# A change to a kernel

A Trainium2 kernel in Tile for eight cores. Each change is traced through the code before it is run; then its result is given, and at the end why.

## The inputs

From the reference program:

~~~python
D_MODEL = 1024
BATCH = 1
SEQ = 1024
DEPTH = 2
GRID_W = 64
ATTN_Q_HEADS = 8
ATTN_KV_HEADS = 2
ATTN_HEAD_DIM = 64
ATTN_WIDTH = ATTN_Q_HEADS * ATTN_HEAD_DIM
ATTN_KV_WIDTH = ATTN_KV_HEADS * ATTN_HEAD_DIM
Q_BLOCK = 128
RET_HEADS = 4
RET_HEAD_DIM = 128
RET_WIDTH = RET_HEADS * RET_HEAD_DIM
RET_CHUNK = 128
N_BRANCHES = 2
ROPE_THETA = 10000.0
EPS = 1e-6
IN_SPLITS = (ATTN_WIDTH, ATTN_KV_WIDTH, ATTN_KV_WIDTH, ATTN_WIDTH,
             RET_WIDTH, RET_WIDTH, RET_WIDTH, RET_WIDTH, N_BRANCHES * D_MODEL)
D_IN = sum(IN_SPLITS)
kernel_name = "hybrid_gqa_retention_gated_encoder"
_drawn_inputs = setup_float32
def setup_float32(seed: int = 0) -> dict:
    key = jax.random.key(0)
    ks = jax.random.split(key, 14)
    f32 = jnp.float32
    x = jax.random.normal(ks[0], (BATCH, SEQ, D_MODEL), f32)
    norm_g = 1.0 + 0.02 * jax.random.normal(ks[1], (DEPTH, D_MODEL), f32)
    w_in = jax.random.normal(ks[2], (DEPTH, D_MODEL, D_IN), f32) * D_MODEL ** -0.5
    attn_q_norm = 1.0 + 0.02 * jax.random.normal(ks[3], (DEPTH, ATTN_HEAD_DIM), f32)
    attn_k_norm = 1.0 + 0.02 * jax.random.normal(ks[4], (DEPTH, ATTN_HEAD_DIM), f32)
    base_logit = jnp.log(2.0 ** (5.0 + jnp.arange(RET_HEADS, dtype=f32)) - 1.0)
    ret_decay_fwd = base_logit[None] + 0.1 * jax.random.normal(ks[5], (DEPTH, RET_HEADS), f32)
    ret_decay_bwd = base_logit[None] + 0.1 * jax.random.normal(ks[6], (DEPTH, RET_HEADS), f32)
    ret_gn_w = 1.0 + 0.02 * jax.random.normal(ks[7], (DEPTH, RET_WIDTH), f32)
    w_branch_attn = jax.random.normal(ks[8], (DEPTH, ATTN_WIDTH, D_MODEL), f32) * ATTN_WIDTH ** -0.5
    w_branch_ret = jax.random.normal(ks[9], (DEPTH, RET_WIDTH, D_MODEL), f32) * RET_WIDTH ** -0.5
    w_out = jax.random.normal(ks[10], (DEPTH, D_MODEL, D_MODEL), f32) * D_MODEL ** -0.5
    final_norm_g = 1.0 + 0.02 * jax.random.normal(ks[11], (D_MODEL,), f32)
    return {"x": x, "norm_g": norm_g, "w_in": w_in, "attn_q_norm": attn_q_norm,
            "attn_k_norm": attn_k_norm, "ret_decay_fwd": ret_decay_fwd,
            "ret_decay_bwd": ret_decay_bwd, "ret_gn_w": ret_gn_w,
            "w_branch_attn": w_branch_attn, "w_branch_ret": w_branch_ret,
            "w_out": w_out, "final_norm_g": final_norm_g}
def setup_float32(seed=0):
    import zlib
    import numpy as np
    out = dict(_drawn_inputs(seed))
    spreads = {}
    factors = {'norm_g': 2.789,
     'attn_q_norm': 8.0,
     'attn_k_norm': 8.0,
     'ret_gn_w': 6.353,
     'final_norm_g': 2.831}
    for name, (base, spread) in spreads.items():
        noise = np.random.default_rng([zlib.crc32(name.encode()), seed]).standard_normal(out[name].shape)
        drawn = base * np.exp(spread * noise) if base else spread * noise
        out[name] = __import__('jax').numpy.asarray(drawn.astype(out[name].dtype))
    for name, factor in factors.items():
        out[name] = (out[name] * factor).astype(out[name].dtype)
    return out
def setup_inputs():
    return {k: jnp.asarray(v).astype(jnp.bfloat16) for k, v in setup_float32(0).items()}
~~~

## The kernel

This version passes the check below. Parts that the changes do not touch are left out, as marked.

~~~python
import numpy as np
from concourse import mybir, bass
from concourse.masks import make_identity
from concourse.libnrt import PhysicalAddress, get_dma_mask_from_physical, logical_to_physical_core_id
F32 = mybir.dt.float32
F16 = mybir.dt.float16
BF16 = mybir.dt.bfloat16
ALU = mybir.AluOpType
ACT = mybir.ActivationFunctionType
AX = mybir.AxisListType
P = 128
NR = 8
EPS = 1e-6
GROUP = [list(range(NR))]
QA, KA, VA, GA, QR, KR, VR, GR, GM = 0, 512, 640, 768, 1280, 1792, 2304, 2816, 3328
OFF_K, OFF_V, OFF_KR, OFF_VR, PAY = 0, 256, 388, 900, 1412
# ... lines 17 to 27 left out
        parts.append(np.stack([c, c], axis=2).reshape(1024, hd))
        parts.append(np.stack([-sn, sn], axis=2).reshape(1024, hd))
    return np.concatenate(parts, axis=1).astype(np.float16)
def kernel(tc, ins, outs):
    nc = tc.nc
    V, S, G, T = nc.vector, nc.scalar, nc.gpsimd, nc.tensor
    pid = nc.sync.partition_id()
    par = pid % 2
# ... lines 36 to 39 left out
    def after(d, ins_):
        tc.add_manual_dep(d.ins, ins_.ins.name,
                          mybir.DependencyInfo(mybir.DependencyClass.Sync, mybir.DependencyReason.DATA),
                          reason="load after exchange")
    def ld(out, in_, depth=2):
        d = nc.sync.dma_start(out=out, in_=in_)
        if len(dma_log) >= depth:
            tc.add_manual_dep(d.ins, dma_log[-depth].ins.name,
# ... lines 48 to 62 left out
    ):
        def t1k(shape, name):
            return tp.tile(shape, F16, name=name, tag="t1k", bufs=15)
        def t2k(shape, dt, name):
            return tp.tile(shape, dt, name=name, tag="t2k", bufs=3)
        rope = cp.tile([P, 2, 384], F16, name="rope")
        rk = cp.tile([P, 1], F32, name="rk")
        gn_rows = cp.tile([16, P], BF16, name="gn_rows")
        qkw = cp.tile([P, 2, 2, 64], BF16, name="qkw")
        dec = cp.tile([P, 2, 8], BF16, name="dec")
        gnw = cp.tile([P, 2, 512], BF16, name="gnw")
        fng = cp.tile([P, 1024], BF16, name="fng")
        xb = [sp.tile([P, 1024], BF16, name=f"xb{m}", tag=("tgL", "tgs")[m]) for m in range(2)]
        nc.sync.dma_start(out=xb[0][:], in_=ins["x"][0, bass.ds(par * P, P), :])
        nc.sync.dma_start(out=xb[1][:], in_=ins["x"][0, bass.ds((1 - par) * P, P), :])
        nc.scalar.dma_start(out=dec[:, 0, :], in_=ins["ret_decay_fwd"].rearrange("l h -> (l h)").partition_broadcast(P))
# ... lines 79 to 84 stand in the diff
            v = src.rearrange("(k p) c -> p k c", p=P)
            o = 0
            for c, n in cols:
                ld(t[:, :, o:o + n], v[:, :, bass.ds(c, n)], depth)
                o += n
            return t
        def load_layer(l):
# ... lines 92 to 110 stand in the diff
                v = src.rearrange("(k p) c -> p k c", p=P)
                for j, c in ((0, par * 512), (1, (1 - par) * 512)):
                    dd = ld(t[:, j], v[:, :, bass.ds(c, 512)])
# ... lines 114 to 116 left out
                d[nm] = t
            for j, c in ((0, par * 512), (1, (1 - par) * 512)):
                t = wp.tile([P, 4, 1024], BF16, name="wt", tag="w")
# ... lines 120 to 128 stand in the diff
        identb = cp.tile([16, 16], BF16, name="identb")
        mhalf = cp.tile([P, 8], F32, name="mhalf")
        kscale = cp.tile([P, 1], F32, name="kscale")
        wz = cp.tile([P, 512], F16, name="wz")
        V.memset(wz[:], 0.0)
        V.memset(mhalf[:], -0.5)
        V.memset(kscale[:], float(np.log(P ** -0.5)))
        iot = sp.tile([P, 8, P], F32, name="iot", tag="AT", bufs=2)
        G.iota(iot[:], pattern=[[-P, 8], [1, P]], base=0, channel_multiplier=-1, allow_small_or_imprecise_dtypes=True)
        make_identity(nc, ident32[:])
        pay = [cp.tile([P, PAY], F16, name=f"pay{l}") for l in range(2)]
        every = cp.tile([P, NR, PAY], F16, name="every")
        qT = cp.tile([65, 8, P], F16, name="qT")
# ... lines 142 to 148 stand in the diff
            G.memset(pay[l][:, OFF_K:OFF_K + 256], 0.0)
            G.memset(pay[l][64:65, OFF_K:OFF_K + 256], 1.0)
            G.memset(pay[l][:, OFF_V:OFF_V + 132], 2.0)
        def keep_warm(n):
            ps = po_.tile([P, 512], F32, name="pso")
            for _ in range(n):
                T.matmul(ps[:], lhsT=wz[:, 0:P], rhs=wz[:], start=True, stop=True)
        junk1 = cp.tile([P, 1], F32, name="junk1")
        lg = cp.tile([P, 16], F32, name="lg")
        l1 = cp.tile([P, 16], F32, name="l1")
        nlg = cp.tile([P, 16], F32, name="nlg")
        gT = cp.tile([P, 16], F32, name="gT")
        dpos = cp.tile([P, 8, P], F16, name="dpos")
        dneg = cp.tile([P, 8, P], F16, name="dneg")
        dm = cp.tile([P, 2, 4, 2, 2, P], F16, name="dm")
        atab = cp.tile([P, 2, 2, 2, 2, 64], F16, name="atab")
        x = cp.tile([P, 1024], F32, name="x")
        x16 = cp.tile([P, 1024], F16, name="x16")
        ssx = cp.tile([P, 2, 2], F32, name="ssx")
        def make_atab(l, t):
            sc = 0.125 if t == 0 else 1.0
            w_ = qkw[:, t, l, :]
            wv = w_.rearrange("p (a f j) -> p a f j", a=2, f=2)
            for m in range(2):
                V.scalar_tensor_tensor(atab[:, l, t, m, 0, :], rope[:, m, 0:64], sc, w_, ALU.mult, ALU.mult)
                sv = rope[:, m, 64:128].rearrange("p (a f j) -> p a f j", a=2, f=2)
                ov = atab[:, l, t, m, 1, :].rearrange("p (a f j) -> p a f j", a=2, f=2)
                for f in range(2):
                    V.scalar_tensor_tensor(ov[:, :, f, :], sv[:, :, f, :], sc, wv[:, :, 1 - f, :], ALU.mult, ALU.mult)
        def rstd_x(l):
            ms = tp.tile([P, 8], F32, name="ms", bufs=4)
            r = tp.tile([P, 8], F32, name="rs", bufs=4)
# ... lines 181 to 199 stand in the diff
            V.tensor_scalar(ms[:, 0:n], ss, inv, EPS, ALU.mult, ALU.add)
            with tc.high_priority():
                G.tensor_tensor(r[:, 0:n], ms[:, 0:n], mhalf[:, 0:n], ALU.pow)
            return r
        def rope_rot(dst, t, tabc, tabs, nh, hd):
            a = t1k([P, 512], "ra")
            b = t1k([P, 512], "rb")
            n = nh * hd
            q = hd // 4
            av = a[:, 0:n].rearrange("p (h d) -> p h d", h=nh)
            tv = t.rearrange("p (h d) -> p h d", h=nh)
            V.tensor_tensor(av, tv, tabc.unsqueeze(1).to_broadcast([P, nh, hd]), ALU.mult)
# ... lines 212 to 214 left out
            for f in range(2):
                V.tensor_tensor(
                    b5[:, :, :, f, :], t5[:, :, :, 1 - f, :],
                    s4[:, :, f, :].unsqueeze(1).to_broadcast([P, nh, 2, q]), ALU.mult)
            V.tensor_tensor(dst, a[:, 0:n], b[:, 0:n], ALU.add)
        def sumsq(src, ss_col, eng):
            junk = t2k([P, 1024], F16, "junk")
            n = src.shape[-1]
            if eng == "act":
# ... lines 224 to 240 stand in the diff
                r = lg_ % 8
                pd = logical_to_physical_core_id(lg_ - r + (r ^ 1), arm.node_id_4, trn_type="TRN2")
                yield r % 2, arm.pa, PhysicalAddress.from_phys(pd)
        def fused_pair(cc, sem, moves):
            for p_, me, peer in each_arm():
                ts = []
                for k, (dst, src0, src1) in enumerate(moves):
                    n = 8 // len(moves)
                    m0 = ((1 << n) - 1) << (k * n)
                    ts.append(bass.RemoteDMATransfer(
                        dma_engine_mask=m0, src=src0, dst=bass.Dst(dst(p_), rid=me.rid, pnc=me.pnc, write_sem=sem.sem)))
                    ts.append(bass.RemoteDMATransfer(
                        dma_engine_mask=m0 << 8, src=src1, dst=bass.Dst(dst(p_), rid=peer.rid, pnc=peer.pnc, write_sem=sem.sem)))
                cc.remote_dma_fused(ts)
        def to_peer(cc, sem, dst, src):
            for p_, me, peer in each_arm():
                cc.remote_dma(dst, src, remote_sem=sem, pid=peer.pnc, routing_id=peer.rid, dma_engine_mask=0xffff)
        dflat = dec[:].rearrange("p a b -> p (a b)")
        V.tensor_scalar(l1[:], dflat, -1.0, None, ALU.mult)
        V.tensor_tensor(l1[:], l1[:], dflat, ALU.min)
        S.activation(l1[:], l1[:], ACT.Exp)
        S.activation(l1[:], l1[:], ACT.Ln, bias=1.0)
# ... lines 263 to 310 stand in the diff
                ugs = sp.tile([P, 2, 512], F16, name="ugs", tag="mT")
                qro, qrr, kr_ = [None] * 2, [None] * 2, [None] * 2
                def sq_red(z, nh):
                    n = nh * 64
                    sq = t2k([P, 512], F32, "sq")
                    S.activation(sq[:, 0:n].rearrange("p (h d) -> p h d", h=nh), z, ACT.Square)
                    ss = tp.tile([P, 8], F32, name="ss", bufs=4)
                    return sq, ss
                def red_ms(sq, ss, nh):
                    V.tensor_reduce(ss[:, 0:nh], sq[:, 0:nh * 64].rearrange("p (h d) -> p h d", h=nh), AX.X, ALU.add)
# ... lines 321 to 327 stand in the diff
                    qrr[m] = t1k([P, 256], "krr")
                    rope_rot(qn[:], zq[:, 256:512], atab[:, l, 0, m, 0, :], atab[:, l, 0, m, 1, :], 4, 64)
                    rope_rot(qrr[m][:], zq[:, 0:256], rope[:, m, 128:256], rope[:, m, 256:384], 2, P)
                    return qn
                def q_scale(m, qn, rs):
                    qro[m] = t1k([P, 256], "qro")
                    V.tensor_tensor(
                        qro[m][:].rearrange("p (h d) -> p h d", h=4), qn[:].rearrange("p (h d) -> p h d", h=4),
                        rs[:, 0:4].unsqueeze(2).to_broadcast([P, 4, 64]), ALU.mult)
                def q_T(m):
                    pt = pb.tile([P, 6, P], F16, name="psb")
                    for h in range(4):
                        T.transpose(pt[0:64, 2 + h, :], qro[m][:, h * 64:(h + 1) * 64], ident[:])
                    for h in range(2):
                        T.transpose(pt[:, h, :], qrr[m][:, h * P:(h + 1) * P], ident[:])
                    V.tensor_copy(out=qsT[:, m], in_=pt[0:64, 2:6, :])
# ... lines 344 to 351 stand in the diff
                    rope_rot(kr_[m][:], zr[:], rope[:, m, 128:256], rope[:, m, 256:384], 2, P)
                def kr_T():
                    pt = pb.tile([P, 2, 2, P], F16, name="psb")
                    for m in range(2):
                        for h in range(2):
                            T.transpose(pt[:, m, h, :], kr_[m][:, h * P:(h + 1) * P], ident[:])
# ... lines 358 to 371 stand in the diff
                def k_rope():
                    kn = t1k([P, 2, 64], "kn")
# ... lines 374 to 403 stand in the diff
                        T.transpose(pt[0:64, m, :], kro[:, m], ident[:])
                    S.copy(py[0:64, OFF_K:OFF_K + 256].rearrange("p (m c) -> p m c", m=2), pt[0:64, 0:2, :])
# ... lines 406 to 431 stand in the diff
                    fused_pair(cc, cc.sems[1], [
                        (lambda p_: qT[0:64, p_ * 4:p_ * 4 + 4, :], qsT[:, 0], qsT[:, 1]),
                        (lambda p_: qrT[:, p_ * 2:p_ * 2 + 2, :], qsR[:, 0], qsR[:, 1])])
                zr1 = kr_copy(1, r1_)
                kr_rope(1, zr1)
# ... lines 437 to 443 stand in the diff
                cc.wait_inc(cc.sems[0], inca, acquire=[every[:, :, 0:OFF_KR]])
                cc.wait_inc(cc.sems[1], 16, acquire=[qT[:], qrT[:]])
# ... lines 446 to 450 left out
                goT = sp.tile([P, 8, P], F16, name="goT", tag="goT")
                goa = sp.tile([P, 512], F16, name="goa")
                tgL = sp.tile([P, 2, 512], F16, name="tgL", tag="tgL")
                tgs = sp.tile([P, 2, 512], F16, name="tgs", tag="tgs")
                def qk1(g, h):
                    ps = pa.tile([P, 2, 512], F32, name="psa")
# ... lines 457 to 460 left out
                def nm_T(g):
                    pt = pb.tile([P, 4, P], F16, name="psb")
                    for h in range(4):
                        T.transpose(pt[0:65, h, :], nmz[:, g * 4 + h, :], ident[:])
                    V.tensor_copy(out=qT[64:65, g * 4:g * 4 + 4, :], in_=pt[64:65])
                PT = [None, None]
                def qk2(g, bs):
                    if PT[g] is None:
                        PT[g] = sp.tile([P, 4, 2, 4, P], F16, name="PT", tag="PT", bufs=2)
                    for b in bs:
                        j, m = b // 2, b % 2
                        ps = pf.tile([P, 512], F32, name="psf")
                        o = OFF_K + m * P
                        T.matmul(ps[:], lhsT=ev[0:65, 2 * j + g, o:o + P],
# ... lines 475 to 481 stand in the diff
                                o = OFF_V + m * 66
                                T.matmul(poa[:, h, :], lhsT=PT[g][:, j, m, h, :], rhs=ev[:, 2 * j + g, o:o + 65],
                                         start=(j == 0 and m == 0), stop=(j == 3 and m == 1))
                    return poa
                def av_out(g, poa):
                    rec = tp.tile([P, 4, 1], F32, name="rec")
# ... lines 488 to 495 stand in the diff
                        T.transpose(pt[:, k, :], goa[:, g * 256 + k * P:g * 256 + (k + 1) * P], ident[:])
                    S.copy(goT[:, g * 2:g * 2 + 2, :], pt[:])
                ATs = [None, None]
                def ret_s(s, jj):
                    if ATs[s] is None:
                        ATs[s] = sp.tile([P, 4, 2, 2, P], F16, name="AT", tag="AT", bufs=2)
                    pr = pa.tile([P, 2, 2, 2, P], F32, name="psa")
                    for j2 in range(2):
                        j = jj * 2 + j2
                        for m in range(2):
                            for hh in range(2):
                                o = OFF_KR + (m * 2 + hh) * P
                                T.matmul(pr[:, j2, m, hh, :], lhsT=ev[:, 2 * j + s, o:o + P], rhs=qrT[:, s * 2 + hh, :],
                                         start=True, stop=True)
                    return pr
                def ret_m(s, jj, pr):
                    V.tensor_tensor(ATs[s][:, jj * 2:jj * 2 + 2], pr[:], dm[:, s, jj * 2:jj * 2 + 2], ALU.mult)
                def ret_av(s, por):
                    for hh in range(2):
                        for j in range(4):
                            for m in range(2):
                                o = OFF_VR + m * 256 + hh * P
# ... lines 518 to 542 stand in the diff
                zmm("gm1", 1, 0, 512, ps[:], range(0, 2))
                qk2(0, (0, 1))
                qk1(1, 1)
                zmm("gm1", 1, 0, 512, ps[:], range(2, 4))
                qk2(0, (2, 3))
                qk1(1, 2)
                zmm("gm1", 1, 0, 512, ps[:], range(4, 6))
                qk2(0, (4, 5))
                qk1(1, 3)
                zmm("gm1", 1, 0, 512, ps[:], range(6, 8))
                qk2(0, (6, 7))
# ... lines 554 to 560 stand in the diff
                qk2(1, (0, 1))
                poa0 = av(0)
                pr01 = ret_s(0, 1)
# ... lines 564 to 571 stand in the diff
                por = po_.tile([P, 4, P], F32, name="pso")
                ret_av(0, por)
# ... lines 574 to 576 left out
                ugw = sp.tile([P, 4, P], F16, name="ugw")
                if l == 0:
                    V.tensor_scalar(gnw[:], gnw[:], 0.5, None, ALU.mult)
                G.tensor_tensor(ugw[:].rearrange("p (s h) c -> p s (h c)", s=2), ug[:, :, 256:512],
                                gnw[:, l, :].rearrange("p (s c) -> p s c", s=2), ALU.mult)
# ... lines 582 to 613 stand in the diff
                branch("wba", 0)
                tg = (tgL, tgR)
# ... lines 616 to 658 stand in the diff
        V.tensor_tensor(xf[:, 512:1024], x[:, 512:1024], fng[:, 512:1024], ALU.mult)
        r = rstd_x(1)
        V.tensor_scalar(ysend[:, 0:512], xf[:, 0:512], r[:, 0:1], None, ALU.mult)
        S.activation(ysend[:, 512:1024], xf[:, 512:1024], ACT.Copy, scale=r[:, 0:1])
        yn = wp.tile([P, 3, 1024], BF16, name="yn", tag="w")
        yf = [wp.tile([P, 4, 512], BF16, name=f"yf{c}", tag="w") for c in range(2)]
        with tc.collective(replica_groups=GROUP, shared_outs=[yn[:], yf[0][:], yf[1][:]], sems=3) as cc:
            for arm in tc.SwitchCoreId([mybir.EngineType.Pool], n=256):
# ... lines 667 to 669 left out
                masks = [get_dma_mask_from_physical(p, phys[0]) for p in phys]
# ... lines 671 to 688 left out
~~~

## The check

Each version is built for the chip and then run in the instruction-level simulator with its race detector on. The run must end, and the outputs must be finite and agree with the reference within bounds. A version can fail by a data race, a semaphore race, a deadlock, NaN or inf, wrong values, a read of memory that it has not written, or a refusal by the build. The simulator fills memory that was never written with NaN and refuses most reads of bytes that still belong to an earlier tile. Tile gives a tile its slot at its first write; tiles of one tag take their slots in the order in which the code first writes them, while other ready work may be reordered; a deadlock over slots is found when the kernel is built. The race detector takes semaphore waits and drains, with what follows from them, as order. Queue order serves between TensorE's matmuls and transposes, except in the row-tile case below; on another engine it does not order a compute instruction's write after an earlier compute instruction's read, whatever the distance. It also counts as data races, when nothing orders them, two engines on one PSUM bank and 32-partition quadrant, reads included; two matmuls from different row tiles of one tiling mode into one bank and quadrant; and two Pool instructions in which different Q7 cores both read or both write the same 16 partitions, the cores being counted from each operand's start partition. A wait on an engine's compute instruction covers its earlier compute instructions. Most reads of SBUF or PSUM bytes last written under another tensor's name are refused, padding included.

## Change 1, to the kernel above

~~~diff
--- before.py
+++ after.py
@@ -79,6 +79,8 @@
         nc.scalar.dma_start(out=dec[:, 1, :], in_=ins["ret_decay_bwd"].rearrange("l h -> (l h)").partition_broadcast(P))
         nc.sync.dma_start(out=rk[:], in_=rank_d[bass.ds(pid, 1), :].to_broadcast([P, 1]))
         nc.scalar.dma_start(out=gn_rows[:], in_=ins["norm_g"].rearrange("l (k p) -> (l k) p", p=P))
+        nc.scalar.dma_start(out=qkw[:, 0], in_=ins["attn_q_norm"].rearrange("l d -> (l d)").partition_broadcast(P))
+        nc.scalar.dma_start(out=qkw[:, 1], in_=ins["attn_k_norm"].rearrange("l d -> (l d)").partition_broadcast(P))
         def wload(src, cols, tag="w", depth=2):
             width = sum(n for _, n in cols)
             t = wp.tile([P, 8, width], BF16, name="wt", tag=tag, bufs=2 if tag == "wkv" else 8)
@@ -92,19 +94,20 @@
             d = {}
             wi = w_in[l]
             d["kv"] = wload(wi, [(KA + par * 64, 64), (VA + par * 64, 64)], "wkv")
-            d["q"] = wload(wi, [(QR + par * 256, 256), (QA + par * 256, 256)])
             if l == 0:
-                nc.sync.dma_start(out=qkw[:, 0], in_=ins["attn_q_norm"].rearrange("l d -> (l d)").partition_broadcast(P))
-                nc.sync.dma_start(out=qkw[:, 1], in_=ins["attn_k_norm"].rearrange("l d -> (l d)").partition_broadcast(P))
                 nc.sync.dma_start(out=rope[:, 0], in_=rope_d[bass.ds(pid * P, P), :])
                 nc.sync.dma_start(out=rope[:, 1], in_=rope_d[bass.ds((pid // 2) * 256 + (1 - par) * P, P), :])
+            d["q"] = wload(wi, [(QR + par * 256, 256), (QA + par * 256, 256)], depth=3)
             d["kr"] = wload(wi, [(KR + par * 256, 256), (VR + par * 256, 256)])
             d["gg"] = wload(wi, [(GA + par * 256, 256), (GR + par * 256, 256)])
             for b in range(2):
                 c0 = GM + b * 1024 + par * 512
-                d[f"gm{b}"] = wload(wi, [(c0, 256), (c0 + 256, 256)], depth=2 - (l == 0))
+                d[f"gm{b}"] = wload(wi, [(c0, 256), (c0 + 256, 256)])
             return d
         def load_late(l, d, gate):
+            if l == 0:
+                nc.sync.dma_start(out=gnw[:], in_=ins["ret_gn_w"].rearrange("l d -> (l d)").partition_broadcast(P))
+                nc.sync.dma_start(out=fng[:], in_=ins["final_norm_g"][:].partition_broadcast(P))
             first = True
             for nm, src in (("wba", w_ba[l]), ("wbr", w_br[l])):
                 t = wp.tile([P, 2, 4, 512], BF16, name="wt", tag="w")
@@ -120,9 +123,6 @@
                 for k2 in range(2):
                     ld(t[:, k2 * 2:k2 * 2 + 2], w_o[l][bass.ds(c + k2 * 256, 256), :].rearrange("(k p) c -> p k c", p=P))
                 d[f"wo{j}"] = t
-            if l == 0:
-                nc.sync.dma_start(out=gnw[:], in_=ins["ret_gn_w"].rearrange("l d -> (l d)").partition_broadcast(P))
-                nc.sync.dma_start(out=fng[:], in_=ins["final_norm_g"][:].partition_broadcast(P))
         wl = load_layer(0)
         ident32 = cp.tile([P, P], F32, name="ident32")
         ident = cp.tile([P, P], F16, name="ident")
@@ -142,7 +142,8 @@
         qrT = cp.tile([P, 4, P], F16, name="qrT")
         ug = cp.tile([P, 2, 512], F16, name="ug")
         tgR = cp.tile([P, 2, 512], F16, name="tgR")
-        hTr = cp.tile([P, 8, P], F16, name="hTr")
+        hTr = cp.tile([P, 1026], F16, name="hTr")
+        rsc = cp.tile([P, 2, 2], F32, name="rsc")
         nmz = cp.tile([P, 8, 65], F16, name="nmz")
         G.memset(nmz[:], 0.0)
         for l in range(2):
@@ -181,19 +182,29 @@
             V.scalar_tensor_tensor(ms[:, 0:1], ssx[:, l, 1:2], 1.0 / 1024, ssx[:, l, 0:1], ALU.mult, ALU.add)
             G.tensor_tensor(r[:, 0:1], ms[:, 0:1], mhalf[:, 0:1], ALU.pow)
             return r
-        def mask_exp(l, h):
-            i = l * 4 + h
-            ef = tp.tile([P, 8, P], F16, name="ef", bufs=2)
-            eb = tp.tile([P, 8, P], F16, name="eb", bufs=2)
-            S.activation(ef[:], dpos[:], ACT.Exp, scale=lg[:, i:i + 1], bias=kscale[:, 0:1])
-            S.activation(eb[:], dneg[:], ACT.Exp, scale=nlg[:, 8 + i:9 + i], bias=kscale[:, 0:1])
-            return h, ef, eb
-        def mask_min(hm):
-            h, ef, eb = hm
-            s, hh = h // 2, h % 2
-            for m in range(2):
-                b = m ^ s
-                V.tensor_tensor(dm[:, s, :, m, hh, :], ef[:, b::2, :], eb[:, b::2, :], ALU.min)
+        class Masks:
+            def __init__(self, l):
+                self.l, self.ne, self.nm, self.t = l, 0, 0, []
+            def exp(self, n=1):
+                for _ in range(n):
+                    h, b = divmod(self.ne, 2)
+                    i = self.l * 4 + h
+                    e = tp.tile([P, 8, P], F16, name="eb" if b else "ef", bufs=2)
+                    if b:
+                        S.activation(e[:], dneg[:], ACT.Exp, scale=nlg[:, 8 + i:9 + i], bias=kscale[:, 0:1])
+                    else:
+                        S.activation(e[:], dpos[:], ACT.Exp, scale=lg[:, i:i + 1], bias=kscale[:, 0:1])
+                    self.t.append(e)
+                    self.ne += 1
+            def min(self):
+                h = self.nm
+                ef, eb = self.t[2 * h:2 * h + 2]
+                s, hh = h // 2, h % 2
+                for m in range(2):
+                    b = m ^ s
+                    V.tensor_tensor(dm[:, s, :, m, hh, :], ef[:, b::2, :], eb[:, b::2, :], ALU.min)
+                self.nm += 1
+        masks = [Masks(l) for l in range(2)]
         def rstd_ms(ss, n, inv):
             ms = tp.tile([P, 8], F32, name="ms", bufs=4)
             r = tp.tile([P, 8], F32, name="rs", bufs=4)
@@ -224,17 +235,17 @@
                 S.activation(junk[:, 0:n], src, ACT.Square, accum_out=ss_col)
             else:
                 V.tensor_tensor_reduce(junk[:, 0:n], src, src, 1.0, 0.0, ALU.mult, ALU.add, ss_col)
-        def norm_pe(src, r):
-            dg = tp.tile([P, P], F16, name="dg")
-            V.tensor_scalar(dg[:], ident[:], r[:, 0:1], None, ALU.mult)
-            pt = pa.tile([P, 8, P], F32, name="psa")
-            for k in range(8):
-                T.matmul(pt[:, k, :], lhsT=src[:, k * P:(k + 1) * P], rhs=dg[:], start=True, stop=True)
-            return pt
-        def norm_out(pt, l, dst):
-            for a, b in ((0, 2), (2, 5), (5, 8)):
-                V.tensor_tensor(dst[:, a:b], pt[:, a:b],
+        def x_T(pt, src, ks=range(8)):
+            for k in ks:
+                T.matmul(pt[:, k, :], lhsT=src[:, k * P:(k + 1) * P], rhs=ident[:], start=True, stop=True)
+        def x_out(pt, l, dst, cuts):
+            dv = dst[:, 0:1024].rearrange("p (k q) -> p k q", k=8)
+            for a, b in cuts:
+                V.tensor_tensor(dv[:, a:b], pt[:, a:b],
                                 gT[:, l * 8 + a:l * 8 + b].unsqueeze(2).to_broadcast([P, b - a, P]), ALU.mult)
+        def rs_half(m, r):
+            V.tensor_copy(out=rsc[:, m, 0:1], in_=r)
+            V.tensor_scalar(rsc[:, m, 1:2], r, 0.5, None, ALU.mult)
         def each_arm():
             for arm in tc.SwitchCoreId([mybir.EngineType.Pool], n=256):
                 lg_ = arm.logical
@@ -263,48 +274,59 @@
         S.activation(junk1[:], kscale[:], ACT.Exp)
         V.tensor_copy(out=ident[:], in_=ident32[:])
         V.tensor_copy(out=identb[:], in_=ident32[0:16, 0:16])
-        V.tensor_scalar(dpos[:], iot[:], rk[:, 0:1], 0.0, ALU.add, ALU.max)
         gps = pb.tile([P, 16], BF16, name="psb")
-        keep_warm(14)
+        keep_warm(9)
         T.transpose(gps[:], gn_rows[:], identb[:])
         for l in range(2):
             w = wl
             shared = [every[:], qT[:], qrT[:], ug[:], tgR[:], hTr[:]]
+            mk = masks[l]
             with tc.collective(replica_groups=GROUP, shared_outs=shared, sems=6) as cc:
-                hTo = sp.tile([P, 8, P], F16, name="hTo")
+                hTo = sp.tile([P, 1026], F16, name="hTo")
                 hTp = hTr
                 if l == 0:
-                    hTp = sp.tile([P, 8, P], F16, name="hTp", tag="goT")
+                    hTp = sp.tile([P, 1026], F16, name="hTp", tag="goT")
                     ss0 = tp.tile([P, 8], F32, name="ss", bufs=4)
                     ss1 = tp.tile([P, 8], F32, name="ss", bufs=4)
-                    sumsq(xb[0][:], ss0[:, 0:1], "dve")
+                    pts = [pa.tile([P, 8, P], F32, name="psa") for m in range(2)]
+                    for m in range(2):
+                        x_T(pts[m], xb[m])
+                    keep_warm(2)
+                    V.tensor_copy(out=gT[:], in_=gps[:])
+                    x_out(pts[0], 0, hTo, ((0, 2), (2, 5), (5, 8)))
+                    sumsq(xb[0][:], ss0[:, 0:1], "act")
+                    sumsq(xb[1][:], ss1[:, 0:1], "act")
+                    x_out(pts[1], 0, hTp, ((0, 2), (2, 5), (5, 8)))
                     r0 = rstd_ms(ss0[:, 0:1], 1, 1.0 / 1024)
-                    sumsq(xb[1][:], ss1[:, 0:1], "dve")
+                    r1 = rstd_ms(ss1[:, 0:1], 1, 1.0 / 1024)
                     V.tensor_scalar(lg[:], dflat, 0.0, None, ALU.min)
                     V.tensor_tensor(lg[:], lg[:], l1[:], ALU.subtract)
                     V.tensor_scalar(nlg[:], lg[:], -1.0, None, ALU.mult)
-                    V.tensor_copy(out=gT[:], in_=gps[:])
-                    r1 = rstd_ms(ss1[:, 0:1], 1, 1.0 / 1024)
-                    pt0 = norm_pe(xb[0], r0)
-                    norm_out(pt0, l, hTo)
-                    pt1 = norm_pe(xb[1], r1)
-                    norm_out(pt1, l, hTp)
+                    rs_half(0, r0[:, 0:1])
+                    rs_half(1, r1[:, 0:1])
                     make_atab(0, 1)
-                    make_atab(0, 0)
+                    V.tensor_scalar(dpos[:], iot[:], rk[:, 0:1], 0.0, ALU.add, ALU.max)
                     V.tensor_scalar(dneg[:], iot[:], rk[:, 0:1], 0.0, ALU.add, ALU.min)
                     G.tensor_copy(out=x[:], in_=xb[0][:])
                 else:
-                    keep_warm(10)
+                    x_T(pt, x16, range(4))
+                    keep_warm(2)
+                    x_T(pt, x16, range(4, 8))
+                    keep_warm(2)
+                    x_out(pt, l, hTo, ((0, 4), (4, 6), (6, 8)))
                     r = rstd_x(0)
-                    pt = norm_pe(x16, r)
-                    keep_warm(4)
-                    norm_out(pt, l, hTo)
+                    V.tensor_copy(out=hTo[:, 1024:1025], in_=r[:, 0:1])
+                    V.tensor_tensor(hTo[:, 1025:1026], r[:, 0:1], hTo[:, 1024:1025], ALU.subtract)
+                    rs_half(0, r[:, 0:1])
+                    for c in range(2):
+                        cs = slice(c * 512, c * 512 + 512)
+                        V.scalar_tensor_tensor(x[:, cs], po[c][:], 0.5, x[:, cs], ALU.mult, ALU.add)
                     to_peer(cc, cc.sems[4], hTr[:], hTo[:])
                     cc.wait_inc(cc.sems[4], 16, acquire=[hTr[:]])
                 hTs = (hTo, hTp)
                 def zmm(nm, m, c0, n, ps, ks=range(8)):
                     for k in ks:
-                        T.matmul(ps, lhsT=hTs[m][:, k, :], rhs=w[nm][:, k, c0:c0 + n], start=(k == 0), stop=(k == 7))
+                        T.matmul(ps, lhsT=hTs[m][:, k * P:(k + 1) * P], rhs=w[nm][:, k, c0:c0 + n], start=(k == 0), stop=(k == 7))
                 py = pay[l]
                 qsT = sp.tile([64, 2, 4, P], F16, name="qsT")
                 qsR = sp.tile([P, 2, 2, P], F16, name="qsR")
@@ -321,7 +343,7 @@
                     return rstd_ms(ss[:, 0:nh], nh, 1.0 / 64)
                 def q_copy(m, ps):
                     zq = t1k([P, 512], "zk")
-                    S.copy(zq[:], ps[:, 0])
+                    S.activation(zq[:], ps[:, 0], ACT.Copy, scale=rsc[:, m, 0:1])
                     return zq
                 def q_rope(m, zq):
                     qn = t1k([P, 256], "qn")
@@ -344,8 +366,9 @@
                     S.copy(qsR[:, m], pt[:, 0:2, :])
                 def kr_copy(m, ps):
                     zr = t1k([P, 256], "zr")
-                    S.copy(zr[:], ps[:, 0, 0:256])
-                    S.copy(py[:, OFF_VR + m * 256:OFF_VR + (m + 1) * 256], ps[:, 0, 256:512])
+                    S.activation(zr[:], ps[:, 0, 0:256], ACT.Copy, scale=rsc[:, m, 0:1])
+                    S.activation(py[:, OFF_VR + m * 256:OFF_VR + (m + 1) * 256], ps[:, 0, 256:512], ACT.Copy,
+                                 scale=rsc[:, m, 0:1])
                     kr_[m] = t1k([P, 256], "krr")
                     return zr
                 def kr_rope(m, zr):
@@ -358,14 +381,15 @@
                     return S.copy(py[:, OFF_KR:OFF_KR + 512].rearrange("p (m g q) -> p m g q", m=2, g=2), pt[:])
                 def gg_out(m, ps):
                     th = t2k([P, 512], F32, "th")
-                    S.activation(th[:], ps[:], ACT.Tanh, scale=0.5)
+                    S.activation(th[:], ps[:], ACT.Tanh, scale=rsc[:, m, 1:2])
                     V.scalar_tensor_tensor(ugs[:, m], th[:], 1.0, ps[:], ALU.add, ALU.mult)
                 def qslot():
                     return pa.tile([P, 2, 512], F32, name="psa")
-                kps = pf.tile([P, 512], F32, name="psf")
+                kps = po_.tile([P, 512], F32, name="pso")
                 zk = t1k([P, 2, 128], "zk")
                 def k_sq():
-                    S.copy(zk[:], kps[:, 0:256].rearrange("p (m c) -> p m c", m=2))
+                    for m in range(2):
+                        S.activation(zk[:, m], kps[:, m * P:(m + 1) * P], ACT.Copy, scale=rsc[:, m, 0:1])
                     r_ = sq_red(zk[:, :, 0:64], 2)
                     G.tensor_copy(out=py[:, OFF_V:OFF_V + 132].rearrange("p (m c) -> p m c", m=2)[:, :, 0:64], in_=zk[:, :, 64:128])
                     return r_
@@ -374,30 +398,10 @@
                     for m in range(2):
                         rope_rot(kn[:, m], zk[:, m, 0:64], atab[:, l, 1, m, 0, :], atab[:, l, 1, m, 1, :], 1, 64)
                     return kn
-                zmm("kv", 0, 0, 128, kps[:, 0:128])
-                if l == 0:
-                    zmm("kv", 1, 0, 128, kps[:, 128:256])
-                    sk = k_sq()
-                    rsk = red_ms(*sk, 2)
-                    kn = k_rope()
-                q0 = qslot()
-                zmm("q", 0, 0, 512, q0[:, 0])
-                zq0 = q_copy(0, q0)
-                sq0 = sq_red(zq0[:, 256:512].rearrange("p (h d) -> p h d", h=4), 4)
-                if l == 1:
-                    zmm("kv", 1, 0, 128, kps[:, 128:256])
-                    sk = k_sq()
-                    rq0 = red_ms(*sq0, 4)
-                    rsk = red_ms(*sk, 2)
-                    kn = k_rope()
-                    qn0 = q_rope(0, zq0)
-                kro = t1k([P, 2, 64], "kro")
-                V.tensor_tensor(kro[:], kn[:], rsk[:, 0:2].unsqueeze(2).to_broadcast([P, 2, 64]), ALU.mult)
-                if l == 0:
-                    rq0 = red_ms(*sq0, 4)
-                    qn0 = q_rope(0, zq0)
-                q1 = qslot()
-                zmm("q", 1, 0, 512, q1[:, 0], range(0, 4) if l == 0 else range(8))
+                def k_out():
+                    kro = t1k([P, 2, 64], "kro")
+                    V.tensor_tensor(kro[:], kn[:], rsk[:, 0:2].unsqueeze(2).to_broadcast([P, 2, 64]), ALU.mult)
+                    return kro
                 def k_send():
                     pt = pb.tile([P, 4, P], F16, name="psb")
                     for m in range(2):
@@ -406,26 +410,56 @@
                     with tc.high_priority():
                         return cc.remote_dma_broadcast_einops(every[:, :, 0:OFF_KR], py[:, 0:OFF_KR], remote_sem=cc.sems[0],
                                                               repeat="R p f -> S p R f")
-                if l == 0:
+                def q_sq(zq):
+                    return sq_red(zq[:, 256:512].rearrange("p (h d) -> p h d", h=4), 4)
+                zmm("kv", 0, 0, 128, kps[:, 0:128])
+                if l == 0:
+                    zmm("kv", 1, 0, 128, kps[:, 128:256])
+                    sk = k_sq()
+                    rsk = red_ms(*sk, 2)
+                    kn = k_rope()
+                    kro = k_out()
+                    make_atab(0, 0)
+                    mk.exp(2)
+                q0 = qslot()
+                zmm("q", 0, 0, 512, q0[:, 0])
+                zq0 = q_copy(0, q0)
+                sq0 = q_sq(zq0)
+                if l == 1:
+                    V.tensor_tensor(rsc[:, 1, 0:1], hTr[:, 1024:1025], hTr[:, 1025:1026], ALU.add)
+                    V.tensor_scalar(rsc[:, 1, 1:2], rsc[:, 1, 0:1], 0.5, None, ALU.mult)
+                    zmm("kv", 1, 0, 128, kps[:, 128:256])
+                    sk = k_sq()
+                    rsk = red_ms(*sk, 2)
+                    rq0 = red_ms(*sq0, 4)
+                    kn = k_rope()
+                    kro = k_out()
+                    qn0 = q_rope(0, zq0)
+                else:
+                    rq0 = red_ms(*sq0, 4)
+                    qn0 = q_rope(0, zq0)
                     inca = k_send()
-                    zmm("q", 1, 0, 512, q1[:, 0], range(4, 8))
+                q1 = qslot()
+                zmm("q", 1, 0, 512, q1[:, 0])
                 q_scale(0, qn0, rq0)
                 zq1 = q_copy(1, q1)
-                sq1 = sq_red(zq1[:, 256:512].rearrange("p (h d) -> p h d", h=4), 4)
-                mk = [mask_exp(l, 0)]
+                sq1 = q_sq(zq1)
+                mk.exp(1)
                 r0_ = qslot()
-                zmm("kr", 0, 0, 512, r0_[:, 0], range(0, 4))
+                zmm("kr", 0, 0, 512, r0_[:, 0], range(0, 6))
                 if l == 1:
                     inca = k_send()
                 rq1 = red_ms(*sq1, 4)
+                qn1 = q_rope(1, zq1)
                 q_T(0)
-                qn1 = q_rope(1, zq1)
-                zmm("kr", 0, 0, 512, r0_[:, 0], range(4, 8))
+                zmm("kr", 0, 0, 512, r0_[:, 0], range(6, 8))
                 zr0 = kr_copy(0, r0_)
                 q_scale(1, qn1, rq1)
                 r1_ = qslot()
                 zmm("kr", 1, 0, 512, r1_[:, 0], range(0, 5))
                 q_T(1)
+                if l == 0:
+                    mk.exp(1)
                 kr_rope(0, zr0)
                 zmm("kr", 1, 0, 512, r1_[:, 0], range(5, 8))
                 with tc.high_priority():
@@ -437,7 +471,7 @@
                 g0_ = pf.tile([P, 512], F32, name="psf")
                 zmm("gg", 0, 0, 512, g0_[:])
                 gate = kr_T()
-                mk.append(mask_exp(l, 1))
+                mk.min()
                 with tc.high_priority():
                     incb = cc.remote_dma_broadcast_einops(every[:, :, OFF_KR:PAY], py[:, OFF_KR:PAY], remote_sem=cc.sems[5],
                                                           repeat="R p f -> S p R f")
@@ -475,7 +509,7 @@
                                  rhs=qT[0:65, g * 4:g * 4 + 4, :], start=True, stop=True)
                         S.activation(PT[g][:, j, m].rearrange("p h q -> p (h q)"), ps[:], ACT.Exp)
                 def av(g):
-                    poa = po_.tile([P, 4, 65], F32, name="pso")
+                    poa = po_.tile([P, 4, 65], F32, name="pso") if g == 0 else pa.tile([P, 4, 65], F32, name="psa")
                     for h in range(4):
                         for j in range(4):
                             for m in range(2):
@@ -488,8 +522,8 @@
                     V.reciprocal(rec[:], poa[:, :, 64:65])
                     oa = t1k([P, 4, 64], "oa")
                     V.tensor_tensor(oa[:], poa[:, :, 0:64], rec[:].to_broadcast([P, 4, 64]), ALU.mult)
-                    V.tensor_tensor(goa[:, g * 256:(g + 1) * 256], oa[:].rearrange("p h d -> p (h d)"),
-                                    ug[:, g, 0:256], ALU.mult)
+                    V.scalar_tensor_tensor(goa[:, g * 256:(g + 1) * 256], oa[:].rearrange("p h d -> p (h d)"),
+                                           rsc[:, 0, 0:1], ug[:, g, 0:256], ALU.mult, ALU.mult)
                 def goa_T(g):
                     pt = pb.tile([P, 2, P], F16, name="psb")
                     for k in range(2):
@@ -518,25 +552,28 @@
                                 T.matmul(por[:, s * 2 + hh, :], lhsT=ATs[s][:, j, m, hh, :], rhs=ev[:, 2 * j + s, o:o + P],
                                          start=(j == 0 and m == 0), stop=(j == 3 and m == 1))
                 def gm_out(m, b, ps):
-                    S.activation((tgL, tgs)[m][:, b], ps[:], ACT.Tanh, scale=0.5)
+                    S.activation((tgL, tgs)[m][:, b], ps[:], ACT.Tanh, scale=rsc[:, m, 1:2])
                 qk1(0, 0)
                 qk1(0, 1)
                 gg_out(0, g0_)
+                if l == 1:
+                    mk.exp(1)
                 g1_ = pf.tile([P, 512], F32, name="psf")
                 zmm("gg", 1, 0, 512, g1_[:], range(0, 4))
                 qk1(0, 2)
                 zmm("gg", 1, 0, 512, g1_[:], range(4, 8))
-                mask_min(mk[0])
+                if l == 0:
+                    mk.exp(1)
                 gg_out(1, g1_)
                 fused_pair(cc, cc.sems[2], [(lambda p_: ug[:, p_, :], ugs[:, 0], ugs[:, 1])])
                 cc.wait_inc(cc.sems[2], 16, acquire=[ug[:]])
                 qk1(0, 3)
-                mk.append(mask_exp(l, 2))
-                mask_min(mk[1])
+                if l == 0:
+                    mk.min()
+                    mk.exp(2)
                 ps = po_.tile([P, 512], F32, name="pso")
                 zmm("gm0", 1, 0, 512, ps[:])
                 gm_out(1, 0, ps)
-                mk.append(mask_exp(l, 3))
                 nm_T(0)
                 qk1(1, 0)
                 ps = po_.tile([P, 512], F32, name="pso")
@@ -554,7 +591,9 @@
                 gm_out(1, 1, ps)
                 to_peer(cc, cc.sems[3], tgR[:], tgs[:])
                 cc.wait_inc(cc.sems[3], 16, acquire=[tgR[:]])
-                mask_min(mk[2])
+                if l == 0:
+                    mk.exp(1)
+                mk.min()
                 pr00 = ret_s(0, 0)
                 nm_T(1)
                 ret_m(0, 0, pr00)
@@ -564,8 +603,9 @@
                 av_out(0, poa0)
                 ret_m(0, 1, pr01)
                 qk2(1, (2, 3))
+                if l == 0:
+                    mk.min()
                 pr10 = ret_s(1, 0)
-                mask_min(mk[3])
                 ret_m(1, 0, pr10)
                 qk2(1, (4, 5))
                 goa_T(0)
@@ -582,32 +622,40 @@
                 gmp = pf.tile([P, 512], F32, name="psf")
                 zmm("gm0", 0, 0, 512, gmp[:], range(0, 3))
                 ret_av(1, por)
-                zmm("gm0", 0, 0, 512, gmp[:], range(3, 8))
+                nx = masks[1] if l == 0 else None
+                if l == 0:
+                    make_atab(1, 1)
+                    make_atab(1, 0)
                 orr = t2k([P, 4, P], F32, "orr")
                 S.copy(orr[:], por[:])
-                gm_out(0, 0, gmp)
+                poa1 = av(1)
+                zmm("gm0", 0, 0, 512, gmp[:], range(3, 8))
                 gor = sp.tile([P, 4, P], F16, name="gor")
                 bst = tp.tile([P, 4, 6], F32, name="bst")
                 mv = tp.tile([P, 4, 2], F32, name="mv")
                 for h in range(4):
                     V.bn_stats(bst[:, h, :], orr[:, h, :])
+                av_out(1, poa1)
+                if l == 0:
+                    nx.exp(1)
+                goa_T(1)
+                gm_out(0, 0, gmp)
                 for h in range(4):
                     V.bn_aggr(mv[:, h, :], bst[:, h, :])
                 rr = rstd_ms(mv[:, :, 1], 4, 1.0)
                 yr = t2k([P, 4, P], F32, "yr")
                 for h in range(4):
                     V.scalar_tensor_tensor(yr[:, h, :], orr[:, h, :], mv[:, h, 0:1], ugw[:, h, :], ALU.subtract, ALU.mult)
-                poa1 = av(1)
-                av_out(1, poa1)
-                goa_T(1)
-                V.tensor_tensor(gor[:], yr[:], rr[:, 0:4].unsqueeze(2).to_broadcast([P, 4, P]), ALU.mult)
-                pa_t = [pf.tile([P, 512], F32, name="psf") for c in range(2)]
-                pr_t = [pa.tile([P, 512], F32, name="psa") for c in range(2)]
+                rr2 = tp.tile([P, 4], F32, name="rr2")
+                V.tensor_scalar(rr2[:], rr[:, 0:4], rsc[:, 0, 0:1], None, ALU.mult)
+                V.tensor_tensor(gor[:], yr[:], rr2[:].unsqueeze(2).to_broadcast([P, 4, P]), ALU.mult)
+                pa_t, pr_t = [None] * 2, [None] * 2
                 def branch(nm, c):
                     i = 0 if nm == "wba" else 1
+                    t = (pf, pa)[i].tile([P, 512], F32, name=("psf", "psa")[i])
                     for k in range(4):
-                        T.matmul((pa_t, pr_t)[i][c][:], lhsT=goT[:, 4 * i + k, :], rhs=w[nm][:, c, k, :],
-                                 start=(k == 0), stop=(k == 3))
+                        T.matmul(t[:], lhsT=goT[:, 4 * i + k, :], rhs=w[nm][:, c, k, :], start=(k == 0), stop=(k == 3))
+                    (pa_t, pr_t)[i][c] = t
                 gmq = po_.tile([P, 512], F32, name="pso")
                 zmm("gm1", 0, 0, 512, gmq[:], range(0, 2))
                 branch("wba", 1)
@@ -616,43 +664,58 @@
                 m0 = [t1k([P, 512], "m0") for c in range(2)]
                 m1 = [t1k([P, 512], "m1") for c in range(2)]
                 mm = [t1k([P, 512], "mm") for c in range(2)]
+                if l == 0:
+                    nx.exp(2)
                 pt = pb.tile([P, 4, P], F16, name="psb")
                 for k in range(4):
                     T.transpose(pt[:, k, :], gor[:, k, :], ident[:])
                 S.copy(goT[:, 4:8, :], pt[:])
                 for c in (1, 0):
                     V.scalar_tensor_tensor(m0[c][:], tg[c][:, 0], 1.0, pa_t[c][:], ALU.add, ALU.mult)
-                zmm("gm1", 0, 0, 512, gmq[:], range(2, 6))
+                zmm("gm1", 0, 0, 512, gmq[:], range(2, 8))
+                gm_out(0, 1, gmq)
                 branch("wbr", 1)
                 branch("wbr", 0)
-                zmm("gm1", 0, 0, 512, gmq[:], range(6, 8))
-                gm_out(0, 1, gmq)
+                if l == 0:
+                    nx.exp(1)
+                    nx.min()
                 mT = sp.tile([P, 8, P], F16, name="mT", tag="mT")
                 po = [pf.tile([P, 512], F32, name="psf") for c in range(2)]
-                for c in (1, 0):
-                    V.scalar_tensor_tensor(m1[c][:], tg[c][:, 1], 1.0, pr_t[c][:], ALU.add, ALU.mult)
-                    V.tensor_tensor(mm[c][:], m0[c][:], m1[c][:], ALU.add)
-                    pt = pb.tile([P, 4, P], F16, name="psb")
+                ptm = pb.tile([P, 8, P], F16, name="psb")
+                def merge(c, a, b):
+                    cs = slice(a * P, b * P)
+                    V.scalar_tensor_tensor(m1[c][:, cs], tg[c][:, 1, cs], 1.0, pr_t[c][:, cs], ALU.add, ALU.mult)
+                    V.tensor_tensor(mm[c][:, cs], m0[c][:, cs], m1[c][:, cs], ALU.add)
+                def merge_T(c, a, b):
+                    for k in range(a, b):
+                        T.transpose(ptm[:, c * 4 + k, :], mm[c][:, k * P:(k + 1) * P], ident[:])
+                    S.copy(mT[:, c * 4 + a:c * 4 + b, :], ptm[:, c * 4 + a:c * 4 + b, :])
+                def w_out(c, o):
+                    cs = slice(o * 512, o * 512 + 512)
                     for k in range(4):
-                        T.transpose(pt[:, k, :], mm[c][:, k * P:(k + 1) * P], ident[:])
-                    S.copy(mT[:, c * 4:c * 4 + 4, :], pt[:])
-                    for o in range(2):
-                        cs = slice(o * 512, o * 512 + 512)
-                        for k in range(4):
-                            T.matmul(po[o][:], lhsT=mT[:, c * 4 + k, :], rhs=w[f"wo{c}"][:, k, cs],
-                                     start=(c == 1 and k == 0), stop=(c == 0 and k == 3))
-                if l == 0:
-                    make_atab(1, 1)
-                    make_atab(1, 0)
+                        T.matmul(po[o][:], lhsT=mT[:, c * 4 + k, :], rhs=w[f"wo{c}"][:, k, cs],
+                                 start=(c == 1 and k == 0), stop=(c == 0 and k == 3))
+                merge(1, 0, 2)
+                merge(1, 2, 4)
+                merge(0, 0, 4)
+                merge_T(1, 0, 2)
+                merge_T(1, 2, 4)
+                w_out(1, 0)
+                merge_T(0, 0, 4)
+                w_out(1, 1)
+                w_out(0, 0)
+                w_out(0, 1)
+                if l == 0:
+                    pt = pa.tile([P, 8, P], F32, name="psa")
+                    nx.min()
+                xo = x16 if l == 0 else x
                 for c in range(2):
                     cs = slice(c * 512, c * 512 + 512)
-                    V.scalar_tensor_tensor(x[:, cs], po[c][:], 0.5, x[:, cs], ALU.mult, ALU.add)
-                    sumsq(x[:, cs], ssx[:, l, c:c + 1], "act")
+                    V.scalar_tensor_tensor(xo[:, cs], po[c][:], 0.5, x[:, cs], ALU.mult, ALU.add)
+                    sumsq(xo[:, cs], ssx[:, l, c:c + 1], "act")
                 V.tensor_scalar(ssx[:, l, 0:1], ssx[:, l, 0:1], 1.0 / 1024, EPS, ALU.mult, ALU.add)
                 if l == 0:
-                    for c in range(2):
-                        cs = slice(c * 512, c * 512 + 512)
-                        V.tensor_copy(out=x16[:, cs], in_=x[:, cs])
+                    nx.exp(2)
         ysend = sp.tile([P, 1024], BF16, name="ysend", tag="tgL")
         xf = sp.tile([P, 1024], F32, name="xf", tag="AT", bufs=2)
         G.tensor_tensor(xf[:, 0:512], x[:, 0:512], fng[:, 0:512], ALU.mult)
~~~

### Trace

1. The hunks, in order.
 - `qkw` loads move to the scalar queue, early.
 - `load_layer`: `rope` loads go before `q`, with depths 3 and 2. `load_late`: `gnw` and `fng` come first.
 - `hTr` becomes `[P, 1026]`; `rsc` `[P,2,2]` F32 is new.
 - `Masks` replaces `mask_exp`/`mask_min` (tags `ef`, `eb`, bufs 2; tile `dm`).
 - `x_T`/`x_out`/`rs_half` replace `norm_pe`/`norm_out`: the transpose is unscaled and rstd is applied later.
 - Layer start: `pts` (two `psa`), `keep_warm`, `hTo`/`hTp` of 1026 columns, `x` updated in layer 1 from the old `po`.
 - Copies out of PSUM take `scale=rsc`; `kps` moves from `psf` to `pso`; the projection code is reordered.
 - `av(1)` goes to `psa`; `goa` and `rr2` take `rsc`.
 - `branch` makes its own tiles; `ptm` `[P,8,P]` in `psb`; `merge`, `merge_T`, `w_out`; layer 0 ends with `x16`, a new `pt` and early masks.

2. Early loads. `make_atab(0, 1)` reads `qkw` and `rope`, both loaded in code before it. `d["q"]` with `depth=3` meets `if len(dma_log) >= depth` and then indexes `-3`, which is in range whenever the test holds. `gnw` has its first reader at `V.tensor_scalar(gnw[:], ...)`, far below, and `fng` after the layers. The call site of `load_late` is left out; only the order inside the function changed.

3. Does deferred rstd keep the mathematics? `x_out` writes x^T times g. `zmm` contracts over channels, so PSUM rows are tokens, and a per-partition `rsc[:, m, 0:1]` is the factor needed. It is applied in `q_copy`, in both halves of `kr_copy` and in `k_sq` for each m. Both tanh uses take `rsc[:, m, 1:2]`, which is r/2. One place stays raw: `V.scalar_tensor_tensor(ugs[:, m], th[:], 1.0, ps[:], ALU.add, ALU.mult)`. Is that factor lost? `fused_pair` sends `ugs[:, 0]` to the core itself and `ugs[:, 1]` to the peer, so `ug` holds this core's own tokens. Attention then multiplies by `rsc[:, 0, 0:1]` in `av_out`, and retention through `rr2`. Each path has the factor once.

4. Could raw values overflow F16? Layer 0 x has rms 1. With the given gains layer 1 x has an rms of order ten, so z is of order tens, and `ugw` (2z times half of a 6.35 weight) of order hundreds to low thousands, below 65504. The squares in `junk` need |x| above 255 to overflow. This closes by magnitude.

5. The peer's rstd in layer 1. Columns 1024 and 1025 of `hTo` get r rounded to F16 and the remainder, and `to_peer(cc, cc.sems[4], hTr[:], hTo[:])` comes after both. `x_out` fills 0:1024, so all 1026 sent columns are written. After `cc.wait_inc(cc.sems[4], 16, acquire=[hTr[:]])` the sum goes to `rsc[:, 1, 0:1]`, before `k_sq` reads it. In layer 0 those columns are neither written nor read, since `hTp` is local and nothing is sent. Offset 2050 is a multiple of 2, the element alignment the Trainium skill asks of an SBUF operand.

6. Masks, counted. Layer 0: `exp(2)`, `exp(1)`, `exp(1)` make four tiles (h0, h1); `min` frees h0; `exp(1)` takes ef of h2; `min` frees h1; `exp(2)` takes eb of h2 and ef of h3; `exp(1)` takes eb of h3. That is 8. Two more `min` calls make four, h3 before `ret_m(1, 0, pr10)`, while h0 and h1 precede `ret_m(0, 0, pr00)`.
 Layer 1 through `nx`: 1+2+1 = 4 exps, `min` h0, `min` h1, `exp(2)` for h2; then in layer 1 `exp(1)` (ef h3), `min` after `kr_T` (h2), `exp(1)` under `l == 1` (eb h3), and the unconditional `min` (h3). Again 8 and 4, with never more than two ef or two eb live. `nx.min` rewrites `dm` after all layer 0 `ret_m` in code, an order Tile tracks. `dpos`, `dneg`, `lg` and `nlg` are written before the first `mk.exp(2)`.

7. PSUM tag `pso`, supposing a single slot (the pool lines are left out). `keep_warm` is never read, so it frees; `kps` lives from the kv matmuls to `k_sq`, with no other `pso` between. The gm tiles, `poa0`, `por` (freed by `S.copy(orr[:], por[:])`) and `gmq` (freed by `gm_out(0, 1, gmq)`) follow one another. Layer 1's `keep_warm(2)` comes after `gmq`. No cycle.

8. Tag `psf`, two slots. `gmp` is read by `gm_out(0, 0, gmp)` before the `branch` calls; the two `wba` tiles are read by the `m0` lines before `w_out` first writes `po`. Question: `po` of layer 0 now lives into layer 1, so is `psf` needed there first? `kps` has left `psf`; the first `psf` in layer 1 is `g0_`, after `V.scalar_tensor_tensor(x[:, cs], po[c][:], 0.5, ...)`. The Python list `po` is rebound only later. Closed.

9. Tag `psa`, two slots of 4096 bytes. `pts` takes both; each `x_out` frees one before `q0` and `q1`. `poa1` is freed by `av_out(1, poa1)` before the two `wbr` tiles, which `merge` frees. The layer-end `pt` is the last binding of that name at kernel scope and is first written by `x_T(pt, x16, range(4))`. One slot remains for `q0`, and `x_out` frees the other.

10. Tag `psb`. `gps` is freed by the `gT` copy. `ptm` is 8*128*2 = 2048 bytes, one bank, first written after the `goT` copy has read the previous `pt`. ScalarE reads part of `ptm` while later transposes write other parts. Is that a bank conflict? Tile serializes any same-bank pair of two engines within a tensor, so no. `pt` in `x_out` spans two banks and is covered the same way.

11. `w_out` order: o=0 gets `w_out(1, 0)` with `start` and then `w_out(0, 0)` with `stop`; o=1 likewise. The two are different tiles, hence different banks, so neither start clears the other's bits. `w_out(1, ·)` reads `mT` 4..7 after both `merge_T(1, ...)`; `w_out(0, ·)` follows `merge_T(0, 0, 4)`.

12. The residual. `x16` = 0.5·po + x uses the untouched `x` (`G.tensor_copy` from `xb[0]`); `x` gets the same update in F32 in layer 1, before its use at that layer's end. In layer 1 `xo = x`, so `xf` reads the final value. `ssx` is computed as `rstd_x` expects.

13. SBUF slots. In `t2k` (3 bufs) at most `sq0` and the k `sq` are live, later `orr` and `yr`. `t1k` has 15 and the reorder stays below that. `hTp` (2052 bytes) shares `goT`; its last read, `gm1` with m=1, precedes `goa_T(0)`. Growth is small, and `dg` is gone.

14. Operand legality. The new pointer scales are F32 `[P,1]` in SBUF, as `ysend` already uses; every VectorE instruction has at most one PSUM input; no Pool instruction gains a PSUM operand. The later `masks = [get_dma_mask_from_physical...]` rebinds the name after its last use.

15. Weighing. No fault was found. The riskiest access is layer 1's read of layer 0's `po` across the collective, which comes in code before layer 1's first `psf` tile, `g0_`. Next is the 1026-column transfer, whose tail columns are written before `to_peer`. What remains is the unseen pool sizes. The forecast is a pass.

Verdict before the run: it passes the check (chance of passing: 82 in 100).

### Result

The version passed the check.

## Why change 1 passed

A near version produced NaN or inf:

~~~text
concourse.bass_interp.WorkerFailure: Worker process crashed during simulation: 2 (exit code 1), 3 (exit code 1), 4 (exit code 1), 5 (exit code 1), 7 (exit code 1), 8 (exit code 1)
Worker 2 raised bass_rust.NonfiniteError: hTo_1766 has 5 nan elements, 0.003807261208576998%
(The other workers' errors are in this exception's `raised`, and on stderr.)
~~~

From that version to this one:

~~~diff
--- before.py
+++ after.py
@@ -316,5 +316,6 @@
                     x_out(pt, l, hTo, ((0, 4), (4, 6), (6, 8)))
                     r = rstd_x(0)
-                    V.tensor_copy(out=hTo[:, 1024:1026].bitcast(F32), in_=r[:, 0:1])
+                    V.tensor_copy(out=hTo[:, 1024:1025], in_=r[:, 0:1])
+                    V.tensor_tensor(hTo[:, 1025:1026], r[:, 0:1], hTo[:, 1024:1025], ALU.subtract)
                     rs_half(0, r[:, 0:1])
                     for c in range(2):
@@ -426,5 +427,5 @@
                 sq0 = q_sq(zq0)
                 if l == 1:
-                    V.tensor_copy(out=rsc[:, 1, 0:1], in_=hTr[:, 1024:1026].bitcast(F32))
+                    V.tensor_tensor(rsc[:, 1, 0:1], hTr[:, 1024:1025], hTr[:, 1025:1026], ALU.add)
                     V.tensor_scalar(rsc[:, 1, 1:2], rsc[:, 1, 0:1], 0.5, None, ALU.mult)
                     zmm("kv", 1, 0, 128, kps[:, 128:256])
@@ -444,6 +445,5 @@
                 zq1 = q_copy(1, q1)
                 sq1 = q_sq(zq1)
-                if l == 0:
-                    mk.exp(1)
+                mk.exp(1)
                 r0_ = qslot()
                 zmm("kr", 0, 0, 512, r0_[:, 0], range(0, 6))
@@ -472,6 +472,5 @@
                 zmm("gg", 0, 0, 512, g0_[:])
                 gate = kr_T()
-                if l == 0:
-                    mk.min()
+                mk.min()
                 with tc.high_priority():
                     incb = cc.remote_dma_broadcast_einops(every[:, :, OFF_KR:PAY], py[:, OFF_KR:PAY], remote_sem=cc.sems[5],
~~~

The easiest place to break is the tail of `hTo`, a `[P, 1026]` F16 tile whose columns 1024 and 1025 carry the fp32 reciprocal rms to the peer. The passing lines store two genuine F16 numbers: `V.tensor_copy(out=hTo[:, 1024:1025], in_=r[:, 0:1])` and the remainder by `ALU.subtract`. The receiver rebuilds the value with `ALU.add` into `rsc[:, 1, 0:1]`. All 1026 columns are written before `to_peer`. The mask lines that also differ write no part of `hTo`: without them layer 1 makes only seven exps and three mins, so mask 3 in `dm` would stay layer 0's, a separate fault that the message does not concern.

The near version stored `r` raw through `hTo[:, 1024:1026].bitcast(F32)`. Its bytes are sound as fp32, but the message judges `hTo_1766` as a tile and counts 5 NaN of 128 × 1026 = 131328 elements, which is 0.003807%. Among the writers of `hTo` only the tail store differs between the versions, so these are halves of fp32 words whose bits, read as F16, have an all-ones exponent. If the low halves are spread evenly, about 1 in 32 of 128, near 4, would be NaN or inf. Unwritten tail columns would hold 256 NaN, not 5. The message names no instruction; the read by `to_peer` is likely.

The deciding rule comes from the message: in most reads in the simulator, data read as F16 must be finite as F16. What the near version's bytes would do on a chip is not run.

The trace in hindsight. The forecast was right. Step 5 decided the risky place: it read the tail as r rounded to F16 plus the remainder, written before the send and summed before `k_sq`. It did not ask whether the stored bits are finite in the tile's own dtype, which the near version shows to be the danger. Step 15 ranked this second, behind the late read of `po`.



Steps 7 to 9 rest on slot counts in left-out pool lines, step 4 on estimated magnitudes and step 13 on an uncounted `t1k` peak. The pass settles these for this run's build and simulation.

To carry over. When a change packs fp32 values into spare columns of an F16 tile, check that each half is finite when read as F16; a rounded value plus its remainder is safe here, while a raw bitcast made NaN.
